# A change to a kernel

A Trainium2 kernel in raw Bass. Each change is traced through the code before it is run; then its result is given, and at the end why.

## The inputs

From the reference program:

~~~python
D_MODEL = 1024
BATCH = 1
SEQ = 256
DEPTH = 2
N_HEADS = 16
HEAD_DIM = D_MODEL // N_HEADS
N_MIXERS = 2
GRID_W = 64
NA_ROWS = 8
NA_COLS = 16
DIL_GROUPS = ((128, 1), (512, 4), (2048, 16))
N_GROUPS = len(DIL_GROUPS)
BAND_BLOCK = 128
D_FF = -(-8 * D_MODEL // (3 * 256)) * 256
RMS_EPS = 1e-6
NEG_INF = -1e30
N_A_LAYERS = (DEPTH + 1) // 2
N_B_LAYERS = DEPTH // 2
MEM_LEN = 256
EPS = 1e-6
N_NORMS = 8
D_FF_2 = 2816
RW_HEADS = 8
RW_HEAD_DIM = 64
RW_WIDTH = RW_HEADS * RW_HEAD_DIM
RW_DECAY_RANK = 64
RW_AAA_RANK = 64
RW_GATE_RANK = 128
RW_LN_EPS = 64e-5
RW_SIZES = (RW_WIDTH, RW_WIDTH, RW_WIDTH, RW_DECAY_RANK, RW_AAA_RANK, RW_GATE_RANK)
RW_IN = 3 * RW_WIDTH + RW_DECAY_RANK + RW_AAA_RANK + RW_GATE_RANK
RT_HEADS = 4
RT_KEY_DIM = 128
RT_VAL_DIM = 128
RT_WIDTH = RT_HEADS * RT_VAL_DIM
RT_CHUNK = 128
RT_ROPE_BASE = 10000.0
RT_SIZES = (RT_HEADS * RT_KEY_DIM, RT_HEADS * RT_KEY_DIM, RT_WIDTH, RT_WIDTH)
RT_IN = 2 * RT_HEADS * RT_KEY_DIM + 2 * RT_WIDTH
def setup_inputs(seed=0):
    out = dict(first_inputs(seed))
    for name, value in second_inputs(seed + 1).items():
        if name != "x":
            out[name + "_2"] = value
    return out
def setup_inputs(seed=0):
    import zlib
    import numpy as np
    out = dict(_drawn_inputs(seed))
    spreads = {}
    factors = {'mem_norm_g_2': 3.376,
     'rw_w2_2': 3.726,
     'rw_a0_2': 3.626,
     'rw_k_k_2': 2.827,
     'rw_ln_g_2': 6.831,
     'rw_ln_b_2': 6.542,
     'rt_gn_g_2': 6.495,
     'rt_gn_b_2': 6.355,
     'dsa_q_norm_g_2': 6.546,
     'dsa_kv_norm_g_2': 8.0,
     'sc_conv_b_2': 55.553}
    for name, (base, spread) in spreads.items():
        noise = np.random.default_rng([zlib.crc32(name.encode()), seed]).standard_normal(out[name].shape)
        drawn = base * np.exp(spread * noise) if base else spread * noise
        out[name] = __import__('jax').numpy.asarray(drawn.astype(out[name].dtype))
    for name, factor in factors.items():
        out[name] = (out[name] * factor).astype(out[name].dtype)
    return out
~~~

## The kernel

This version passes the check below. Parts that the changes do not touch are left out, as marked.

~~~python
from contextlib import ExitStack
import numpy as np
import concourse.bass as bass
from concourse import mybir
P = 128
D = 1024
T = 256
KT = D // P
FF = 2816
FT = FF // P
CHUNK = 2048
HEADS, HD = 16, 64
# ... lines 13 to 18 left out
AXX = mybir.AxisListType.X
# ... lines 20 to 60 left out
def build_program(nc, stages, wstream, xin, xtok, memin, memtok, vecs_d, gains_d, consts_d, rpb, small, out):
    NCH = n_chunks(stages)
    with ExitStack() as ctx:
        def sb(name, shape, dt=F32):
            return ctx.enter_context(nc.sbuf_tensor(name, shape, dt))
# ... lines 66 to 103 left out
        power = sb("power", [P, 4])
# ... lines 105 to 113 left out
        ident = cst[:, 0:128]
# ... lines 115 to 117 left out
        acc = [ctx.enter_context(nc.psum_tensor(f"acc{i}", [P, 512], F32)) for i in range(4)]
        pj = [ctx.enter_context(nc.psum_tensor(f"pj{i}", [P, 512], F32)) for i in range(3)]
        mb = ctx.enter_context(nc.psum_tensor("mb", [P, 512], F32))
        def v(name, k):
            return vecs[:, VCOL[name] + k:VCOL[name] + k + 1]
# ... lines 123 to 170 left out
        def mm3(o, slot, b, k_hi, k_lo, first, last, inc=None):
# ... lines 172 to 183 left out
        def tile_fm(bank, half, slot, hs=xh, ls=xl, off=0, lofs=0):
# ... lines 185 to 212 left out
        def link(dve, ins):
            n_v[0] += 1
            ins.then_inc(vchain, 1)
            dve.wait_ge(vchain, n_v[0])
# ... lines 217 to 224 left out
        def act_hi(act, g, gs, it, c):
# ... lines 226 to 229 left out
            nc.scalar.activation(whi[:, gs, :], raw[:, gs, :], ACT.Copy).then_inc(w_hi, 1)
# ... lines 231 to 262 left out
        def stats_pool(gp, tag, cols, c0):
            gp.wait_ge(*at(tag, "mv", 1))
            nc.gpsimd.tensor_tensor(cols, ss[:, c0:c0 + 2], power[:, 0:2], ALU.pow).then_inc(sg(tag, "rs"), 1)
        def post_pool(gp, tag):
            for t in range(2):
                gp.wait_ge(*at(tag, "mv", t + 1))
# ... lines 269 to 282 left out
        def pre_hi(act, tag, gain, perm, k):
# ... lines 284 to 286 left out
            nc.scalar.activation(xh[:, k, :] if not perm else perm_view(xh[:, k, :]),
                                 src if not perm else natural(src), ACT.Copy,
                                 scale=v(gain, k)).then_inc(sg(tag, "hi"), 1)
# ... lines 290 to 413 left out
        def proj_pe(pe, w, n, tiles):
            def body(c, g, gs, it, p, ps):
# ... lines 416 to 418 left out
                tiles(c, (gs - w.g) % 3, pj[ps], gs).then_inc(w_used, 1)
# ... lines 420 to 481 left out
        def attn_dve(dve, tag, units, u0, finish, after=lambda i: None, busy=()):
# ... lines 483 to 517 left out
        def attn_act(act, tag, units, u0, finish, after=lambda i: None):
# ... lines 519 to 549 left out
        def split_out(tag, perm, o_bank=o_bank):
# ... lines 551 to 554 left out
            def hi(grp):
                nc.scalar.activation(dst(AR[:, grp, :]), src(o_bank(grp)), ACT.Copy).then_inc(sg(tag, "oh"), 1)
# ... lines 557 to 564 left out
        def ffn(tag, s, nxt):
# ... lines 566 to 570 left out
            def pe_f(pe, w):
# ... lines 572 to 578 left out
            def dve_f(dve, w):
                def body(c, g, gs, it, p, ps):
                    dve.wait_ge(w_used, g + 1)
                    nc.vector.tensor_tensor(GU.rearrange("p (a t) -> p a t", a=2),
                                            pj[ps][:, :].rearrange("p (a t) -> p a t", a=2),
                                            rP[:, None, :].to_broadcast([P, 2, T]), ALU.mult).then_inc(pj_free, 1)
# ... lines 585 to 598 left out
            def act_f(act, w):
                def body(c, g, gs, it, p, ps):
# ... lines 601 to 605 left out
                    nc.scalar.activation(TH, GU[:, 0:T], ACT.Tanh, scale=0.5).then_inc(sg(tag, "th"), 1)
                    act.wait_ge(*at(tag, "m", c + 1))
                    nc.scalar.activation(AR[:, bass.ds(c, 1), :] if not isinstance(c, int) else AR[:, c, :],
                                         M, ACT.Copy).then_inc(sg(tag, "hi2"), 1)
# ... lines 610 to 621 left out
        def first_keys(w, mt):
            at_ = [0, 0, 0]
            def fill(pe, n, g=0):
# ... lines 625 to 629 left out
                for i in range(at_[0], at_[0] + n):
                    half, k = divmod(i, KT)
# ... lines 632 to 664 left out
        def mem_pool(gp, mt):
            gp.wait_ge(*at(mt, "mv", 1))
            nc.gpsimd.tensor_tensor(mem_rs, mn[:, 4:6], power[:, 0:2], ALU.pow).then_inc(sg(mt, "rs"), 1)
        def mixer(tag, kind, s, nxt):
# ... lines 669 to 687 left out
            def all_units(p0):
                us = [U for ps_ in range(4) for U in (na_units if na else dil_units)(ps_)]
# ... lines 690 to 692 left out
            def na_units(ps_):
                QB, KB, VB = QBs[ps_ % 2], KBs[ps_ % 2], VBs[ps_ % 2]
                heads = (slice(0, 64), slice(64, 128))
# ... lines 696 to 720 left out
            def pe_f(pe, w):
# ... lines 722 to 750 left out
            def dve_f(dve, w):
# ... lines 752 to 792 left out
            def act_f(act, w):
# ... lines 794 to 797 left out
            def load(sp):
# ... lines 799 to 805 left out
        def xattn(tag, kind, s, nxt):
            XH = 4
# ... lines 808 to 810 left out
            Q = take(XH, T)
# ... lines 812 to 821 left out
            def pe_f(pe, w):
# ... lines 823 to 839 left out
            def dve_f(dve, w):
# ... lines 841 to 858 left out
            def act_f(act, w):
# ... lines 860 to 863 left out
        def dsa(tag, kind, s, nxt):
# ... lines 865 to 871 left out
            U = take(4, T + 2)
# ... lines 873 to 902 left out
            def pe_f(pe, w):
# ... lines 904 to 924 left out
                for i in range(4):
                    last = nc.tensor.matmul(acc[0][:, i * P:(i + 1) * P], nt[:, 8 + i:9 + i].to_broadcast([P, P]),
                                            ident, start=True, stop=True)
# ... lines 928 to 969 left out
            def dve_f(dve, w):
# ... lines 971 to 1027 left out
                nc.vector.scalar_tensor_tensor(MBs, MBs, -1e30, CA, ALU.add, ALU.add).then_inc(S("mask"), 1)
# ... lines 1029 to 1037 left out
            def act_f(act, w):
                for c in range(9):
                    act_phase(act, w, 1, is_proj=True)
                    if c == 1:
                        act.wait_ge(pj_free, 3 + w.p)
                        for k in range(3):
                            nc.scalar.activation(C2[:, k, :], CQ[:, k, :], ACT.Square).then_inc(S("sq"), 1)
                act.wait_ge(S("q"), 3)
                for d, bank in ((QT[:, 0:2], acc[1]), (QT[:, 2:4], acc[2]), (QI[:, 0:2], acc[3]), (QI[:, 2:4], pj[0])):
                    nc.scalar.activation(d.rearrange("p a t -> p (a t)"), bank[:, :], ACT.Copy).then_inc(S("qc"), 1)
                nc.scalar.activation(CT.rearrange("p a t -> p (a t)"), mb[:, 0:T], ACT.Copy).then_inc(S("qc"), 1)
                act.wait_ge(S("ql"), 1)
                for b in range(4):
                    nc.scalar.activation(QL[:, 2 * b:2 * b + 2, :].rearrange("p a t -> p (a t)"), acc[b][:, :],
                                         ACT.Copy).then_inc(S("qlc"), 1)
# ... lines 1053 to 1059 left out
                def fin(grp):
                    nc.scalar.activation(OL[:, grp, :], o_bank(grp), ACT.Copy).then_inc(sg(tag, "od"), 1)
                attn_act(act, tag, units, 0, fin)
                act.wait_ge(S("cv"), 4)
                for k in range(4):
                    nc.scalar.activation(AR[:, 4 + k, :], hb[:, k, :], ACT.Copy).then_inc(S("oh"), 1)
# ... lines 1066 to 1072 left out
            def load(act):
# ... lines 1074 to 1077 left out
        def group_norm(dve, Y, n, sq, st, eps):
            m = Y.shape[1]
            link(dve, nc.vector.tensor_reduce(st[:, 0:m], Y, AXX, ALU.add))
            link(dve, nc.vector.tensor_scalar(st[:, 0:m], st[:, 0:m], 1.0 / n, None, ALU.mult))
            link(dve, nc.vector.tensor_tensor(Y, Y, st[:, 0:m].unsqueeze(2).to_broadcast([P, m, n]), ALU.subtract))
            link(dve, nc.vector.tensor_tensor(sq, Y, Y, ALU.mult))
            link(dve, nc.vector.tensor_reduce(st[:, m:2 * m], sq, AXX, ALU.add))
            link(dve, nc.vector.tensor_scalar(st[:, m:2 * m], st[:, m:2 * m], 1.0 / n, eps, ALU.mult, ALU.add))
            rsqrt(dve, st[:, 0:m], st[:, m:2 * m], m, st[:, 2 * m:3 * m], st[:, 3 * m:4 * m])
            return nc.vector.tensor_tensor(Y, Y, st[:, 0:m].unsqueeze(2).to_broadcast([P, m, n]), ALU.mult)
        def rwrt(tag, kind, s, nxt):
            RH, C = 8, 64
# ... lines 1090 to 1100 left out
            ART = f(0, 4, 2, 2, P)
            BT = f(2048, 4, T)
            KTt = f(3072, 4, T)
            Z = f(2048, 16, P)
            V = f(4096, 4, T)
            G = f(5120, 4, T)
            TM = f(6144, 3, 2, 512)
# ... lines 1108 to 1112 left out
            LEV = f(9728, 6, P)
            EC = f(10496, 4, 4)
            W1 = f(10560, 2, 512)
            YP = f(11584, 2, 512)
            AM = f(12608, 16, 4, P)
# ... lines 1118 to 1121 left out
            ZT = [Sb[:, a, :].rearrange("p (u n) -> p u n", n=P) for a in range(2)] + \
                 [PTb[:, a, :].rearrange("p (u n) -> p u n", n=P) for a in range(2)]
            ST = Sb[:, :, :].rearrange("p a (b h n) -> p (a b) h n", b=2, n=C)
# ... lines 1125 to 1141 left out
            YF = f(0, 4, T)
            rw_stat = AM[:, 8, 3, :]
# ... lines 1144 to 1147 left out
            def hrows(h):
                return slice(64 * (h % 2), 64 * (h % 2) + 64)
            def u4(bank):
                return bank[:, :].rearrange("p (a n) -> p a n", n=P)
            def pe_f(pe, w):
                tt = lambda t: slice(t * P, (t + 1) * P)
# ... lines 1154 to 1167 left out
                rb = [pj[0], pj[1], pj[2], mb]
# ... lines 1169 to 1182 left out
                for h in range(4):
                    for t in range(2):
                        last = nc.tensor.transpose(acc[2 + h // 2][:, (h % 2) * T + t * P:(h % 2) * T + (t + 1) * P],
                                                   O[:, t, h * P:(h + 1) * P], ident)
# ... lines 1187 to 1189 left out
                for i in range(4):
                    nc.tensor.matmul(pj[i // 2][:, (i % 2) * T:(i % 2 + 1) * T], WA2[0:64, i * P:(i + 1) * P],
# ... lines 1192 to 1200 left out
                for i in range(4):
                    last = nc.tensor.matmul((pj[2], mb)[i // 2][:, (i % 2) * T:(i % 2 + 1) * T], blk, KS[:, i, :],
                                            start=True, stop=True)
                last.then_inc(Sx("ss"), 1)
                for t in range(2):
                    if t == 0:
                        pe.wait_ge(Sx("lrd"), 6)
                    for i in range(4):
                        last = nc.tensor.transpose(acc[t][:, i * P:(i + 1) * P], V[:, i, tt(t)], ident)
# ... lines 1210 to 1217 left out
                for x, src in enumerate((BT, KTt)):
                    for t in range(2):
                        bank = (acc[0], acc[1], pj[0], pj[1])[2 * x + t]
                        for i in range(4):
                            last = nc.tensor.transpose(bank[:, i * P:(i + 1) * P], src[:, i, tt(t)], ident)
                        last.then_inc(Sx("tt"), 1)
                pe.wait_ge(Sx("bvd"), 1)
                ub = [acc[2], acc[3], pj[2], mb]
                for u in range(16):
                    t, h = divmod(u, 8)
                    rr = hrows(h)
                    if u >= 4:
                        pe.wait_ge(Sx("am"), u - 3)
                    ar = ART[rr, h // 2, t, :, :].rearrange("p a n -> p (a n)")
                    nc.tensor.matmul(ub[u % 4][:, 0:T], BT[rr, h // 2, tt(t)], ar, start=True, stop=True)
                    last = nc.tensor.matmul(ub[u % 4][:, T:2 * T], KTt[rr, h // 2, tt(t)], ar, start=True, stop=True)
                    last.then_inc(Sx("ap"), 1)
                pe.wait_ge(Sx("am"), 16)
                pe.wait_ge(Sx("ttc"), 4)
                for kind_, banks in ((2, (acc[0], acc[1])), (3, (pj[0], pj[1]))):
                    for u in range(16):
                        t, h = divmod(u, 8)
                        last = nc.tensor.matmul(banks[t][:, h * C:(h + 1) * C], AM[:, u, kind_, :],
# ... lines 1241 to 1314 stand in the diff
                pe.wait_ge(Sx("rdy"), 8)
                out_pe(pe, w, 8, 8, tag, "rdy", nxt, lambda pe, c: mem_pe(pe, nmt, c),
                       first_keys(w, nmt))
            def dve_f(dve, w):
                nc.vector.memset(Sb[:, 0, 0:1], 0.0)
                nc.vector.memset(Sb[:, 1, 0:1], 0.0).then_inc(Sx("pad"), 1)
                dve.wait_ge(Sx("pad"), 1)
                rw_dst = [R[:, i] for i in range(4)] + [K_[:, i] for i in range(4)] + [V[:, i] for i in range(4)] \
                    + [XWG[:, 0], XWG[:, 1]]
                for c in range(15):
                    dve.wait_ge(w_used, w.g + 1)
                    bank = pj[w.p % 3]
                    for half in range(2):
                        src = bank[:, half * T:(half + 1) * T]
                        i = 2 * c + half
# ... lines 1330 to 1333 left out
                        elif i < 12:
                            x = nc.vector.tensor_scalar(RV[:, half, (c - 4) * T:(c - 3) * T], src,
                                                        rsc[:, 2 + half:3 + half], None, ALU.mult)
                        elif i < 16:
                            x = nc.vector.tensor_tensor(RG[:, i - 12, :], src, rP[:, :], ALU.mult)
                        else:
# ... lines 1340 to 1343 left out
                            x = nc.vector.scalar_tensor_tensor(rw_dst[n], SH, v("mu", n), tp[:, 1:T + 1],
                                                               ALU.mult, ALU.add)
# ... lines 1346 to 1352 left out
                for n, i in enumerate((4, 5, 6, 7, 0, 1, 2, 3)):
                    if n:
                        dve.wait_ge(Sx("rot"), n)
                    X = (RQ if i < 4 else RK)[:, i % 4, :]
                    link(dve, nc.vector.tensor_tensor(M2, acc[i // 2][:, (i % 2) * T:(i % 2 + 1) * T], ROS, ALU.mult))
                    link(dve, nc.vector.tensor_tensor(X, X, ROC, ALU.mult))
                    nc.vector.tensor_tensor(X, X, M2, ALU.add).then_inc(Sx("rot"), 1)
                rb = [pj[0], pj[1], pj[2], mb]
# ... lines 1361 to 1367 left out
                group_norm(dve, O.rearrange("p t (h n) -> p (t h) n", n=P), P,
# ... lines 1369 to 1371 left out
                for h in range(4):
                    Y = O2[:, h // 2, (h % 2) * T:(h % 2 + 1) * T]
                    link(dve, nc.vector.tensor_scalar(Y, acc[2 + h // 2][:, (h % 2) * T:(h % 2 + 1) * T], v("gn_g", h),
                                                      v("gn_b", h), ALU.mult, ALU.add))
                    link(dve, nc.vector.scalar_tensor_tensor(TG[:, h, :], TG[:, h, :], 1.0, RG[:, h, :],
                                                             ALU.add, ALU.mult))
                    nc.vector.scalar_tensor_tensor(Y, TG[:, h, :], 0.5, Y, ALU.mult, ALU.mult)\
                        .then_inc(Sx("rend"), 1)
                for h in range(4):
                    dve.wait_ge(Sx("rhi"), h + 1)
                    Y = O2[:, h // 2, (h % 2) * T:(h % 2 + 1) * T]
                    nc.vector.tensor_tensor(AR[:, 12 + h, :], Y, AR[:, 4 + h, :].bitcast(F32), ALU.subtract)\
# ... lines 1384 to 1392 left out
                nc.vector.tensor_scalar(XWG[:, 1, :], XWG[:, 1, :], 0.5, 0.5, ALU.mult, ALU.add)\
                    .then_inc(Sx("lin"), 1)
                dve.wait_ge(Sx("ss"), 1)
                for b in range(2):
                    link(dve, nc.vector.tensor_scalar(SS[:, b * 512:(b + 1) * 512], (pj[2], mb)[b][:, :], 1e-24, None,
# ... lines 1398 to 1402 left out
                link(dve, nc.vector.tensor_scalar(LD, LD, 1.0, -0.5 * LAM, ALU.add, ALU.mult))
                link(dve, nc.vector.tensor_scalar(A, A, 0.5, 0.5, ALU.mult, ALU.add))
                for i in range(4):
                    link(dve, nc.vector.tensor_tensor_scan(out=L[:, i, :], data0=SCANM, data1=LD[:, i, :], initial=0.0,
                                                           op0=ALU.mult, op1=ALU.add))
                nc.vector.tensor_tensor(LD, L, LD, ALU.subtract).then_inc(Sx("L"), 1)
                for i in range(4):
                    link(dve, nc.vector.tensor_scalar(T1[:, i, :], A[:, i, :], -1.0, v("k_a", i), ALU.add, ALU.mult))
                link(dve, nc.vector.scalar_tensor_tensor(K_, T1, 1.0, K_, ALU.add, ALU.mult))
# ... lines 1412 to 1418 left out
                for t in range(2):
                    ts_ = slice(t * P, (t + 1) * P)
                    x = nc.vector.tensor_tensor(ART[:, :, t, 1, :], R[:, :, ts_], E1[:, :, ts_], ALU.mult)
                x.then_inc(Sx("tld"), 1)
                link(dve, nc.vector.tensor_copy(EC, E1.rearrange("p h (c n) -> p h c n", n=C)[:, :, :, C - 1]))
                nc.vector.tensor_tensor(BT, A, E2, ALU.mult).then_inc(Sx("tld"), 1)
                nc.vector.tensor_tensor(KTt, K_, E2, ALU.mult).then_inc(Sx("tld"), 1)
                for t in range(2):
                    ts_ = slice(t * P, (t + 1) * P)
                    x = nc.vector.scalar_tensor_tensor(ART[:, :, t, 0, :], KK[:, :, ts_], -1.0, LD[:, :, ts_],
# ... lines 1429 to 1432 left out
                    x = nc.vector.tensor_tensor(V[:, i, :], V[:, i, :], acc[2 + i // 2][:, (i % 2) * T:(i % 2 + 1) * T],
                                                ALU.mult)
                x.then_inc(Sx("bvd"), 1)
                ub = [acc[2], acc[3], pj[2], mb]
                dve.wait_ge(Sx("tld"), 4)
                dve.wait_ge(Sx("masks"), 32)
                for u in range(16):
# ... lines 1440 to 1479 stand in the diff
                    cr = slice(64 * half, 64 * half + 64)
                    if c:
                        dve.wait_ge(Sx("x"), c)
                        for odd in range(2):
                            hv = lambda a: a.rearrange("p (a b n) -> p a b n", b=2, n=C)[:, :, odd, :]
                            x = nc.vector.tensor_tensor(hv(X1[cr, :]), acc[odd][cr, 0:4 * C].rearrange(
                                "p (a n) -> p a n", n=C), hv(W1[cr, t, :]), ALU.add)
                        x.then_inc(Sx("X"), 1)
                    dve.wait_ge(Sx("up"), c + 1)
                    nc.vector.tensor_copy(Uv(t)[cr], acc[2][cr, :].rearrange("p (a n) -> p a n", n=P))\
                        .then_inc(Sx("U"), 1)
                    if c < 3:
                        dve.wait_ge(Sx("sp"), c + 1)
                        src = acc[3][:, 0:4 * C].rearrange("p (a n) -> p a n", n=C)
                        if c:
                            link(dve, nc.vector.tensor_tensor(ST[:, c, :, :], src, ST[:, c - 1, :, :], ALU.add))
                            src = ST[:, c, :, :]
# ... lines 1497 to 1520 stand in the diff
                    dve.wait_ge(Sx("rhi"), 5 + i)
                    nc.vector.tensor_tensor(AR[:, 8 + i, :], YF[:, i, :], AR[:, i, :].bitcast(F32), ALU.subtract)\
                        .then_inc(Sx("rdy"), 1)
                out_dve(dve, w, 8, lambda dve, c: mem_dve(dve, nmt, c))
            def act_f(act, w):
                for c in range(15):
                    act_phase(act, w, 1, is_proj=True)
                act.wait_ge(pj_free, 3 + w.p)
                fl = lambda a: a.rearrange("p a t -> p (a t)")
                nc.scalar.activation(fl(TG), fl(RG), ACT.Tanh, scale=0.5).then_inc(Sx("tg"), 1)
                nc.scalar.activation(XWG[:, 1, :], XWG[:, 1, :], ACT.Tanh, scale=0.5).then_inc(Sx("sxg"), 1)
                nc.scalar.activation(XWG[0:64, 0, :], XWG[0:64, 0, :], ACT.Tanh).then_inc(Sx("lin"), 2)
                for h in range(4):
                    act.wait_ge(Sx("rend"), h + 1)
                    nc.scalar.activation(AR[:, 4 + h, :], O2[:, h // 2, (h % 2) * T:(h % 2 + 1) * T], ACT.Copy)\
                        .then_inc(Sx("rhi"), 1)
                act.dma_start(AMASK, c_dram("amask")).then_inc(Sx("masks"), 16)
                act.dma_start(LEV.rearrange("p a n -> p (a n)"), c_dram("levels")).then_inc(Sx("masks"), 16)
                act.wait_ge(Sx("kk"), 4)
                nc.scalar.activation(KS, KK, ACT.Square).then_inc(Sx("kks"), 1)
                act.wait_ge(Sx("h0"), 1)
                act.wait_ge(Sx("lr"), 1)
                for dst, banks, off in ((LD, (pj[0], pj[1]), HW0), (A, (acc[0], acc[1]), HA0)):
                    for i in range(4):
                        x = nc.scalar.activation(dst[:, i, :], banks[i // 2][:, (i % 2) * T:(i % 2 + 1) * T], ACT.Tanh,
                                                 scale=0.5, bias=off[:, i:i + 1])
                    x.then_inc(Sx("lrd"), 2)
                for b in range(2):
                    nc.scalar.activation(fl(G[:, 2 * b:2 * b + 2, :]), acc[2 + b][:, :], ACT.Copy)\
                        .then_inc(Sx("lrd"), 1)
                for t in range(2):
                    act.wait_ge(Sx("vt"), t + 1)
                    nc.scalar.activation(TM[:, 2, t, :], acc[t][:, :], ACT.Copy).then_inc(Sx("vtc"), 1)
                act.wait_ge(Sx("L"), 1)
                nc.scalar.activation(fl(E1), fl(L), ACT.Exp).then_inc(Sx("e"), 1)
                nc.scalar.activation(fl(E2), fl(L), ACT.Exp, scale=-1.0).then_inc(Sx("e"), 1)
                nc.scalar.activation(fl(LD), fl(LD), ACT.Exp).then_inc(Sx("e"), 1)
                for n in range(4):
                    x, t = divmod(n, 2)
                    act.wait_ge(Sx("tt"), n + 1)
# ... lines 1561 to 1570 stand in the diff
                act.wait_ge(Sx("rdy"), 8)
                mem_load(act, nmt)
                out_act(act, w, s, 8, lambda act, c: mem_act(act, nmt, c))
            def load(act):
                for dst, src in ((DEC.rearrange("p a n -> p (a n)"), c_dram("decay")), (ROC, c_dram("rot_c")),
                                 (ROS, c_dram("rot_s")), (SCANM, c_dram("scan")), (SWP, c_dram("swap"))):
# ... lines 1577 to 1583 stand in the diff
            fns = from_stage[kind](f"s{s}", kind, s, f"s{s + 1}pre" if s + 1 < len(stages) else None)
            plan.append((s, kind, idx, fns))
        block = ctx.enter_context(nc.Block())
        def half_of(kind, idx):
            return 0.5 if kind == "ffn" and idx >= 2 else 1.0
        @block.sync
        def _(sp):
            sp.dma_start(vecs[:, :], vecs_d).then_inc(sem("in_vecs"), 16)
# ... lines 1592 to 1608 left out
            for i, (h, t) in enumerate(((0, 0), (0, 1), (1, 0), (1, 1))):
                sp.wait_ge(*at("end", "x", i + 1))
                hh = slice(h * 512, (h + 1) * 512)
# ... lines 1612 to 1614 left out
        def _(act):
            w = Walk()
            act.wait_ge(sem("power"), 1)
            nc.scalar.activation(rsc[:, 0:1], power[:, 0:1], ACT.Copy)
            act.wait_ge(sem("in_vecs"), 16)
            for i in range(2):
# ... lines 1621 to 1624 left out
                nc.scalar.activation(whi[:, i, :], raw[:, i, :], ACT.Copy).then_inc(w_hi, 1)
# ... lines 1626 to 1628 left out
            nc.scalar.activation(whi[:, 2, :], raw[:, 2, :], ACT.Copy).then_inc(w_hi, 1)
            for s, kind, idx, fns in plan:
                fns[2](act, w)
# ... lines 1632 to 1638 left out
        def _(dve):
# ... lines 1640 to 1651 left out
            for s, kind, idx, fns in plan:
                fns[1](dve, w)
# ... lines 1654 to 1658 left out
                post_dve(dve, w, f"s{s}post", half_of(kind, idx), nxt)
        @block.gpsimd
        def _(gp):
            nc.gpsimd.memset(power[:, :], -0.5).then_inc(sem("power"), 1)
            gp.wait_ge(sem("power"), 1)
            stats_pool(gp, "s0pre", rsc[:, 2:4], 8)
            for s, kind, idx, fns in plan:
                if kind == "dsa":
# ... lines 1667 to 1672 stand in the diff
                if s + 1 < len(plan):
                    stats_pool(gp, f"s{s + 1}pre", rsc[:, 2:4], 8)
        @block.tensor
        def _(pe):
            w = Walk()
            pe.wait_ge(sem("in_cst"), 16)
            split_tag.append("s0pre")
            after_chunk.append(lambda: bcast_pe(pe, "s0pre", rsc[:, 2:4]))
            for s, kind, idx, fns in plan:
                fns[0](pe, w)
                if s + 1 < len(plan):
                    split_tag.append(f"s{s + 1}pre")
def extra_tiles(kind, idx, w):
# ... lines 1686 to 1688 left out
    if kind == "rwrt":
# ... lines 1690 to 1706 left out
def qkv_tiles(W, heads):
    out = []
    for a, b in zip(heads[::2], heads[1::2]):
# ... lines 1710 to 1722 left out
def ffn_weights(idx, w):
    if idx < 2:
        return w["ffn_w_gate"][idx], w["ffn_w_up"][idx], w["ffn_w_down"][idx]
    l, j = divmod(idx - 2, 2)
    return w["ffn_w_gate_2"][l, j], w["ffn_w_up_2"][l, j], w["ffn_w_down_2"][l, j]
def out_weight(kind, idx, w):
    if kind == "ffn":
        return ffn_weights(idx, w)[2]
    return {"na": w["na_w_o"][0], "dil": w["dil_w_o"][0], "rwrt": w["ev_w_out_2"][0], "dsa": w["od_w_out_2"][0],
            "xa": w["xa_wo_2"][idx if kind == "xa" else 0]}[kind]
def host_arrays(stages, w):
    chunks = []
    for kind, idx in stages:
# ... lines 1736 to 1743 left out
    for kind, idx in STAGES:
        if kind == "ffn" and idx < 2:
            a = (w["norm_ffn_pre"][idx], w["norm_ffn_post"][idx])
        elif kind in ("na", "dil"):
            i = 0 if kind == "na" else 1
            a = (w["norm_mix_pre"][i], w["norm_mix_post"][i])
        else:
            l, j = {("ffn", 2): (0, 0), ("rwrt", 0): (0, 2), ("xa", 0): (0, 4), ("ffn", 3): (0, 6),
# ... lines 1752 to 1754 left out
    gains.update(mem_g=w["mem_norm_g_2"], mu=w["rw_mu_2"][0], w0=w["rw_w0_2"][0], a0=w["rw_a0_2"][0],
                 k_k=w["rw_k_k_2"][0], k_a=w["rw_k_a_2"][0], r_k=w["rw_r_k_2"][0], ln_g=w["rw_ln_g_2"][0],
                 ln_b=w["rw_ln_b_2"][0], gn_g=w["rt_gn_g_2"][0], gn_b=w["rt_gn_b_2"][0],
# ... lines 1758 to 1775 left out
def const_tables():
    f = np.float32
    i = np.arange(P)
    c = {"ident": np.eye(P), "ones": np.ones((P, P)), "blk": (i[:, None] // 64 == i[None] // 64) * 1.0,
# ... lines 1780 to 1787 left out
    for t in range(2):
        tq = tok[t * P:(t + 1) * P]
        d = np.abs(tq[:, None] - tok[None])
        own = d[:, t * P:(t + 1) * P]
        same = lambda m: (tq[:, None] - tq[None]) % m == 0
        dist[:, t, :T] = np.where(d <= 64, d, 1e32)
        dist[:, t, T:T + P] = np.where(same(4), own, 1e32)
        dist[:, t, T + P:] = np.where(same(16), own, 1e32)
# ... lines 1796 to 1835 left out
~~~

## The check

Each version is built for the chip and then run in the instruction-level simulator with its race detector on. The run must end, and the outputs must be finite and agree with the reference within bounds. A version can fail by a data race, a semaphore race, a deadlock, NaN or inf, wrong values, a read of memory that it has not written, or a refusal by the build. The simulator fills memory that was never written with NaN and refuses most reads of bytes that still belong to an earlier tile.

## Change 1, to the kernel above

~~~diff
--- before.py
+++ after.py
@@ -1241,74 +1241,93 @@
                                                 TM[:, 2, t, h * C:(h + 1) * C], start=True, stop=True)
                     last.then_inc(Sx("wy"), 1)
                 zb = [acc[2], acc[3], pj[2], mb]
-                for lv in range(6):
+                za = [acc[0], acc[1], pj[0], pj[1]]
+                def turned(g):
+                    for j in range(4):
+                        last = nc.tensor.transpose(zb[g][:, j * P:(j + 1) * P], Z[:, 4 * g + j, :], ident)
+                    last.then_inc(Sx("ZTp"), 1)
+                for g in range(4):
+                    pe.wait_ge(Sx("zi"), g + 1)
+                    turned(g)
+                for lv in range(1, 6):
+                    n = 4 * (lv - 1)
                     for g in range(4):
-                        pe.wait_ge(Sx("E"), 4 * lv + g + 1)
-                        pe.wait_ge(Sx("zt"), 4 * lv + g + 1)
-                        if lv:
-                            pe.wait_ge(Sx("zn"), 4 * (lv - 1) + g + 1)
+                        pe.wait_ge(Sx("E"), n + g + 1)
+                        pe.wait_ge(Sx("zt"), n + g + 1)
                         for j in range(4):
-                            u = 4 * g + j
-                            last = nc.tensor.matmul(zb[g][:, j * P:(j + 1) * P], AM[:, u, 2, :], ZT[g][:, j, :],
+                            last = nc.tensor.matmul(zb[g][:, j * P:(j + 1) * P], AM[:, 4 * g + j, 2, :], ZT[g][:, j, :],
                                                     start=True, stop=True)
                         last.then_inc(Sx("Qp"), 1)
                     for g in range(4):
-                        pe.wait_ge(Sx("Q"), 4 * lv + g + 1)
-                        if lv == 0 and g == 0:
-                            pe.wait_ge(Sx("wyc"), 4)
-                        za = (acc[0], acc[1], pj[0], pj[1])[g]
+                        pe.wait_ge(Sx("Q"), n + g + 1)
+                        if lv == 1:
+                            pe.wait_ge(Sx("wyc"), g + 1)
+                        else:
+                            pe.wait_ge(Sx("zn"), n - 4 + g + 1)
                         for j in range(4):
-                            u = 4 * g + j
-                            last = nc.tensor.matmul(za[:, j * P:(j + 1) * P], AM[:, u, 3, :], Z[:, u, :],
-                                                    start=True, stop=True)
+                            last = nc.tensor.matmul(za[g][:, j * P:(j + 1) * P], AM[:, 4 * g + j, 3, :],
+                                                    Z[:, 4 * g + j, :], start=True, stop=True)
                         last.then_inc(Sx("Zp"), 1)
-                        if lv < 5:
-                            for j in range(4):
-                                u = 4 * g + j
-                                last = nc.tensor.matmul(zb[g][:, j * P:(j + 1) * P], Z[:, u, :], AM[:, u, 3, :],
-                                                        start=True, stop=True)
-                            last.then_inc(Sx("ZTp"), 1)
-                pe.wait_ge(Sx("zn"), 24)
+                    if lv < 5:
+                        for g in range(4):
+                            pe.wait_ge(Sx("zn"), n + g + 1)
+                            turned(g)
+                pe.wait_ge(Sx("zn"), 20)
                 yb = [pj[0], pj[1], pj[2], mb]
+                def hcol(h):
+                    return slice((h // 2) * C, (h // 2 + 1) * C)
+                def own(t, h):
+                    return AM[:, 4 * t + h // 2, 2, (h % 2) * C:(h % 2 + 1) * C]
+                def from_state(c, first):
+                    t, half = divmod(c, 2)
+                    cr = slice(64 * half, 64 * half + 64)
+                    for h in range(RH):
+                        last = nc.tensor.matmul(yb[2 * t + h % 2][cr, hcol(h)], ART[hrows(h), h // 2, t, 1, cr],
+                                                ST[hrows(h), c - 1, h // 2, :], start=first and h < 2, stop=True,
+                                                skip_group_check=True)
+                    return last
+                def from_own(t, heads, first):
+                    for h in heads:
+                        last = nc.tensor.matmul(yb[2 * t + h % 2][:, hcol(h)], AM[:, 8 * t + h, 1, :], own(t, h),
+                                                start=first and h < 2, stop=True, skip_group_check=True)
+                    return last
                 for c in range(4):
                     t, half = divmod(c, 2)
                     cr = slice(64 * half, 64 * half + 64)
                     if c:
                         pe.wait_ge(Sx("S"), c)
                         for h in range(RH):
-                            nc.tensor.matmul(acc[h % 2][cr, (h // 2) * C:(h // 2 + 1) * C],
-                                             ART[hrows(h), h // 2, t, 0, cr], ST[hrows(h), c - 1, h // 2, :],
-                                             start=True, stop=True)
+                            last = nc.tensor.matmul(acc[h % 2][cr, hcol(h)], ART[hrows(h), h // 2, t, 0, cr],
+                                                    ST[hrows(h), c - 1, h // 2, :], start=True, stop=True)
+                        last.then_inc(Sx("x"), 1)
+                    if c < 3:
                         for h in range(RH):
-                            last = nc.tensor.matmul(yb[2 * t + h % 2][cr, (h // 2) * C:(h // 2 + 1) * C],
-                                                    ART[hrows(h), h // 2, t, 1, cr], ST[hrows(h), c - 1, h // 2, :],
-                                                    start=True, stop=True)
-                        last.then_inc(Sx("x"), 1)
+                            nc.tensor.matmul(acc[3][hrows(h), hcol(h)], TM[cr, 1, t, h * C:(h + 1) * C],
+                                             TM[cr, 2, t, h * C:(h + 1) * C], start=h < 2, stop=False,
+                                             skip_group_check=True)
+                    else:
+                        from_state(1, False).then_inc(Sx("y"), 1)
+                    if c:
                         pe.wait_ge(Sx("X"), c)
                     for h in range(RH):
                         last = nc.tensor.matmul(acc[2][cr, h * C:(h + 1) * C], Z[cr, 8 * t + h, cr],
                                                 X1[cr, h * C:(h + 1) * C] if c else W1[cr, 0, h * C:(h + 1) * C],
                                                 start=True, stop=True)
                     last.then_inc(Sx("up"), 1)
+                    if c > 1:
+                        from_state(c, True)
                     pe.wait_ge(Sx("U"), c + 1)
                     if c < 3:
                         for h in range(RH):
-                            o = acc[3][hrows(h), (h // 2) * C:(h // 2 + 1) * C]
-                            nc.tensor.matmul(o, TM[cr, 0, t, h * C:(h + 1) * C],
-                                             AM[cr, 4 * t + h // 2, 2, (h % 2) * C:(h % 2 + 1) * C],
-                                             start=True, stop=False)
-                            last = nc.tensor.matmul(o, TM[cr, 1, t, h * C:(h + 1) * C],
-                                                    TM[cr, 2, t, h * C:(h + 1) * C], start=False, stop=True)
+                            last = nc.tensor.matmul(acc[3][hrows(h), hcol(h)], TM[cr, 0, t, h * C:(h + 1) * C],
+                                                    own(t, h)[cr], start=False, stop=True, skip_group_check=True)
                         last.then_inc(Sx("sp"), 1)
+                    if c in (1, 2):
+                        from_own(0, range(4 * (c - 1), 4 * c), c == 1)
+                from_own(1, range(RH), False).then_inc(Sx("y"), 1)
                 for t in range(2):
-                    for h in range(RH):
-                        last = nc.tensor.matmul(acc[t][:, h * C:(h + 1) * C], AM[:, 8 * t + h, 1, :],
-                                                AM[:, 4 * t + h // 2, 2, (h % 2) * C:(h % 2 + 1) * C],
-                                                start=True, stop=True)
-                last.then_inc(Sx("y2"), 1)
-                pe.wait_ge(Sx("ygn"), 1)
-                for i in range(4):
-                    for t in range(2):
+                    pe.wait_ge(Sx("ygn"), t + 1)
+                    for i in range(4):
                         last = nc.tensor.transpose(acc[2 + i // 2][:, (i % 2) * T + t * P:(i % 2) * T + (t + 1) * P],
                                                    YP[:, t, i * P:(i + 1) * P], ident)
                 last.then_inc(Sx("yt"), 1)
@@ -1440,40 +1459,34 @@
                     dve.wait_ge(Sx("ap"), u + 1)
                     nc.vector.tensor_tensor(AM[:, u].rearrange("p a n -> p (a n)"), ub[u % 4][:, :], AMASK, ALU.mult)\
                         .then_inc(Sx("am"), 1)
+                for g in range(4):
+                    nc.vector.tensor_tensor(Z[:, 4 * g:4 * g + 4, :], AM[:, 4 * g:4 * g + 4, 0, :],
+                                            LEV[:, 0, None, :].to_broadcast([P, 4, P]), ALU.mult).then_inc(Sx("zm"), 1)
+                for g in range(4):
+                    dve.wait_ge(Sx("zm"), g + 1)
+                    nc.vector.tensor_tensor(Z[:, 4 * g:4 * g + 4, :], Z[:, 4 * g:4 * g + 4, :],
+                                            ident[:, None, :].to_broadcast([P, 4, P]), ALU.add).then_inc(Sx("zi"), 1)
+                def level(lv, g):
+                    nc.vector.tensor_tensor(AM[:, 4 * g:4 * g + 4, 2, :], AM[:, 4 * g:4 * g + 4, 0, :],
+                                            LEV[:, lv, None, :].to_broadcast([P, 4, P]), ALU.mult).then_inc(Sx("E"), 1)
+                za = [acc[0], acc[1], pj[0], pj[1]]
                 dve.wait_ge(Sx("wy"), 2)
-                for x_, banks in ((W1, (acc[0], acc[1])), (YP, (pj[0], pj[1]))):
-                    for t in range(2):
-                        nc.vector.tensor_copy(x_[:, t, :], banks[t][:, :]).then_inc(Sx("wyc"), 1)
-                dve.wait_ge(Sx("am"), 16)
                 for g in range(4):
-                    nc.vector.tensor_copy(Z[:, 4 * g:4 * g + 4, :], ident[:, None, :].to_broadcast([P, 4, P]))\
-                        .then_inc(Sx("zi"), 1)
-                    nc.vector.tensor_copy(ZT[g], ident[:, None, :].to_broadcast([P, 4, P])).then_inc(Sx("zt"), 1)
-                zb = [acc[2], acc[3], pj[2], mb]
+                    level(1, g)
+                for g in range(4):
+                    nc.vector.tensor_copy((W1, YP)[g // 2][:, g % 2, :], za[g][:, :]).then_inc(Sx("wyc"), 1)
                 dve.wait_ge(Sx("zi"), 4)
-                for lv in range(6):
+                for lv in range(1, 6):
+                    n = 4 * (lv - 1)
                     for g in range(4):
                         us = slice(4 * g, 4 * g + 4)
-                        if lv == 0:
-                            nc.vector.tensor_tensor(AM[:, us, 2, :], AM[:, us, 0, :],
-                                                    LEV[:, lv, None, :].to_broadcast([P, 4, P]), ALU.mult)\
-                                .then_inc(Sx("E"), 1)
-                    for g in range(4):
-                        us = slice(4 * g, 4 * g + 4)
-                        dve.wait_ge(Sx("Zp"), 4 * lv + g + 1)
+                        dve.wait_ge(Sx("Zp"), n + g + 1)
+                        if lv > 1:
+                            dve.wait_ge(Sx("zn"), n - 4 + g + 1)
+                        nc.vector.tensor_tensor(Z[:, us, :], Z[:, us, :], u4(za[g]), ALU.add).then_inc(Sx("zn"), 1)
                         if lv < 5:
-                            dve.wait_ge(Sx("ZTp"), 4 * lv + g + 1)
-                        nc.vector.tensor_tensor(Z[:, us, :], Z[:, us, :],
-                                                u4((acc[0], acc[1], pj[0], pj[1])[g]), ALU.add).then_inc(Sx("zn"), 1)
-                        if lv < 5:
-                            nc.vector.tensor_tensor(ZT[g], ZT[g], u4(zb[g]), ALU.add).then_inc(Sx("zt"), 1)
-                            nc.vector.tensor_tensor(AM[:, us, 2, :], AM[:, us, 0, :],
-                                                    LEV[:, lv + 1, None, :].to_broadcast([P, 4, P]), ALU.mult)\
-                                .then_inc(Sx("E"), 1)
-                    dve.wait_ge(Sx("zn"), 4 * lv + 4)
-                    if lv < 5:
-                        dve.wait_ge(Sx("zt"), 4 * lv + 8)
-                        dve.wait_ge(Sx("E"), 4 * lv + 8)
+                            level(lv + 1, g)
+                dve.wait_ge(Sx("zn"), 20)
                 Uv = lambda t: AM[:, 4 * t:4 * t + 4, 2, :]
                 for c in range(4):
                     t, half = divmod(c, 2)
@@ -1497,24 +1510,32 @@
                         nc.vector.tensor_tensor(ST[:, c, :, :], src, EC[:, :, c:c + 1].to_broadcast([P, 4, C]),
                                                 ALU.mult).then_inc(Sx("S"), 1)
                         dve.wait_ge(Sx("S"), c + 1)
-                dve.wait_ge(Sx("y2"), 1)
                 yb = [pj[0], pj[1], pj[2], mb]
+                heads = lambda a: a.rearrange("p (h n) -> p h n", n=C)
+                spread = lambda a: a.unsqueeze(2).to_broadcast([P, RH, C])
+                stat = [[rw_stat[:, 32 * t + 8 * i:32 * t + 8 * i + 8] for i in range(4)] for t in range(2)]
                 for t in range(2):
-                    link(dve, nc.vector.tensor_tensor(YP[:, t, :], YP[:, t, :], acc[t][:, :], ALU.add))
-                for t in range(2):
-                    rr = slice(64, 128) if t == 0 else slice(0, 128)
+                    dve.wait_ge(Sx("y"), t + 1)
                     for odd in range(2):
                         hv = lambda a: a.rearrange("p (a b n) -> p a b n", b=2, n=C)[:, :, odd, :]
-                        link(dve, nc.vector.tensor_tensor(hv(YP[rr, t, :]), hv(YP[rr, t, :]),
-                                                          yb[2 * t + odd][rr, 0:4 * C].rearrange("p (a n) -> p a n", n=C),
-                                                          ALU.add))
-                group_norm(dve, YP.rearrange("p t (h n) -> p (t h) n", n=C), C,
-                           W1.rearrange("p t (h n) -> p (t h) n", n=C), rw_stat, 64e-5).then_inc(Sx("ygn"), 1)
-                dve.wait_ge(Sx("yt"), 1)
+                        x = nc.vector.tensor_tensor(hv(YP[:, t, :]), hv(YP[:, t, :]),
+                                                    yb[2 * t + odd][:, 0:4 * C].rearrange("p (a n) -> p a n", n=C), ALU.add)
+                    link(dve, x)
+                    link(dve, nc.vector.tensor_reduce(stat[t][0], heads(YP[:, t, :]), AXX, ALU.add))
+                    nc.vector.scalar_tensor_tensor(heads(YP[:, t, :]), spread(stat[t][0]), -1.0 / C, heads(YP[:, t, :]),
+                                                   ALU.mult, ALU.add).then_inc(Sx("yc"), 1)
+                for t in range(2):
+                    dve.wait_ge(Sx("yq"), t + 1)
+                    link(dve, nc.vector.tensor_reduce(stat[t][1], heads(W1[:, t, :]), AXX, ALU.add))
+                    nc.vector.tensor_scalar(stat[t][2], stat[t][1], 1.0 / C, 64e-5, ALU.mult, ALU.add)\
+                        .then_inc(Sx("yv"), 1)
+                for t in range(2):
+                    dve.wait_ge(Sx("yr"), t + 1)
+                    nc.vector.tensor_tensor(heads(YP[:, t, :]), heads(YP[:, t, :]), spread(stat[t][3]), ALU.mult)\
+                        .then_inc(Sx("ygn"), 1)
                 for i in range(4):
                     Y = YF[:, i, :]
-                    link(dve, nc.vector.tensor_scalar(Y, acc[2 + i // 2][:, (i % 2) * T:(i % 2 + 1) * T], v("ln_g", i),
-                                                      v("ln_b", i), ALU.mult, ALU.add))
+                    dve.wait_ge(Sx("yl"), i + 1)
                     link(dve, nc.vector.tensor_tensor(Y, Y, V[:, i, :], ALU.add))
                     nc.vector.tensor_tensor(Y, Y, G[:, i, :], ALU.mult).then_inc(Sx("yf"), 1)
                 for i in range(4):
@@ -1561,10 +1582,24 @@
                     nc.scalar.activation(TM[:, x, t, :], (acc[0], acc[1], pj[0], pj[1])[n][:, :], ACT.Copy)\
                         .then_inc(Sx("ttc"), 1)
                 zb = [acc[2], acc[3], pj[2], mb]
-                for lv in range(6):
+                def turned(lv):
                     for g in range(4):
-                        act.wait_ge(Sx("Qp"), 4 * lv + g + 1)
+                        act.wait_ge(Sx("ZTp"), 4 * lv + g + 1)
+                        nc.scalar.activation(ZT[g], u4(zb[g]), ACT.Copy).then_inc(Sx("zt"), 1)
+                turned(0)
+                for lv in range(1, 6):
+                    for g in range(4):
+                        act.wait_ge(Sx("Qp"), 4 * (lv - 1) + g + 1)
                         nc.scalar.activation(AM[:, 4 * g:4 * g + 4, 3, :], u4(zb[g]), ACT.Copy).then_inc(Sx("Q"), 1)
+                    if lv < 5:
+                        turned(lv)
+                for t in range(2):
+                    act.wait_ge(Sx("yc"), t + 1)
+                    nc.scalar.activation(W1[:, t, :], YP[:, t, :], ACT.Square).then_inc(Sx("yq"), 1)
+                act.wait_ge(Sx("yt"), 1)
+                for i in range(4):
+                    nc.scalar.activation(YF[:, i, :], acc[2 + i // 2][:, (i % 2) * T:(i % 2 + 1) * T], ACT.Identity,
+                                         scale=v("ln_g", i), bias=v("ln_b", i)).then_inc(Sx("yl"), 1)
                 for i in range(4):
                     act.wait_ge(Sx("yf"), i + 1)
                     nc.scalar.activation(AR[:, i, :], YF[:, i, :], ACT.Copy).then_inc(Sx("rhi"), 1)
@@ -1577,7 +1612,12 @@
                     act.dma_start(dst, src).then_inc(Sx("ld"), 16)
                 act.dma_start(WA2, small[:, SCOL["wa2"][0]:SCOL["wa2"][0] + 512]).then_inc(Sx("ld"), 16)
                 act.dma_start(G2, small[:, SCOL["g2"][0]:SCOL["g2"][0] + 512]).then_inc(Sx("ld"), 16)
-            return pe_f, dve_f, act_f, load
+            def pool_f(gp):
+                for t in range(2):
+                    gp.wait_ge(Sx("yv"), t + 1)
+                    nc.gpsimd.tensor_tensor(rw_stat[:, 32 * t + 24:32 * t + 32], rw_stat[:, 32 * t + 16:32 * t + 24],
+                                            power[:, 0:1].to_broadcast([P, RH]), ALU.pow).then_inc(Sx("yr"), 1)
+            return pe_f, dve_f, act_f, load, pool_f
         from_stage = {"ffn": lambda tag, k, s, nxt: ffn(tag, s, nxt), "na": mixer, "dil": mixer, "xa": xattn, "dsa": dsa, "rwrt": rwrt}
         plan = []
         for s, (kind, idx) in enumerate(stages):
@@ -1667,6 +1707,8 @@
                     gp.wait_ge(sem(f"s{s}_mv"), 1)
                     nc.gpsimd.tensor_tensor(nt[:, 8:12], nt[:, 0:4], power[:, 0:4], ALU.pow)\
                         .then_inc(sem(f"s{s}_rs"), 1)
+                if kind == "rwrt":
+                    fns[4](gp)
                 if kind in ("dsa", "rwrt"):
                     mem_pool(gp, f"s{s + 1}m")
                 post_pool(gp, f"s{s}post")
~~~

### Trace

1. Hunks in order.
- PE: the level 0 products are replaced by transposes of Z into zb (acc[2], acc[3], pj[2], mb; semaphore ZTp). Levels 1..5 use Qp and Zp with za (acc[0], acc[1], pj[0], pj[1]). The state loop gets `from_state` and `from_own`, accumulating in yb (pj[0], pj[1], pj[2], mb). `y` replaces `y2`, and `ygn` now counts to 2.
- DVE, solve: Z is built from AM slot 0 and LEV (`zm`, `zi`). `level` writes AM slot 2 (`E`). The `wyc` copies are moved. The ZT writes and `dve.wait_ge(Sx("am"), 16)` are removed.
- DVE, end: a normalisation per t with `y`, `yc`, `yq`, `yv`, `yr`, `ygn`, `yl`; the stats are in rw_stat.
- ACT: ZT copies (`zt`), Q copies, Square into W1, Identity into YF.
- Pool: `pool_f` does pow on rw_stat (`yr`), called through `fns[4](gp)`.

2. Z bytes. Z is `f(2048, 16, P)`, columns 2048..4095, which is BT (2048..3071) plus KTt (3072..4095). Is Z overwritten while PE still reads those? The DVE loop ends after `dve.wait_ge(Sx("ap"), u + 1)` with u=15, so all 16 pairs of BT/KTt matmuls are done. The transposes of BT and KTt are earlier on PE, and the Trainium skill's TensorE page says matmuls start and complete in program order. The `wy` matmuls read only AM and TM. The overwrite is ordered.

3. AM slot 0 into Z. Writer: `nc.vector.tensor_tensor(AM[:, u]..., ub[u % 4][:, :], AMASK, ALU.mult).then_inc(Sx("am"), 1)`, u=0..15. Reader, directly after on DVE: `nc.vector.tensor_tensor(Z[:, 4 * g:4 * g + 4, :], AM[:, 4 * g:4 * g + 4, 0, :], ...)`. The old code had `dve.wait_ge(Sx("am"), 16)` before its readers of slot 0. Does another wait cover them?
- PE before unit u waits `am` for `u - 3` when u >= 4. For u=15 that is am >= 12. So DVE's wait for ap=16 implies units 0..11 complete.
- g=0 reads units 0..3, g=1 reads 4..7, g=2 reads 8..11: covered.
- g=3 reads units 12..15, whose increments are am=13..16. PE waits am 16 only after issuing ap 16, and DVE sees that only through `wy` 2, which it waits for after both Z loops. Nothing between unit 12..15's writes and the g=3 read waits for them.
So the g=3 read is a same-engine read after write without a semaphore.

4. Does the queue order close it? The Trainium skill's VectorE page says that the DRAIN does not make a same-engine read after write safe and that the compiler treats it as needing a semaphore. It also reports that one intervening DVE op removed the staleness measured on silicon; here three `zm` operations lie between, so real values may well be right. The race detector judges ordering, however. The surrounding code waits on its own DVE increments even at a distance: `dve.wait_ge(Sx("zm"), g + 1)` at g=0 follows three unrelated `zm` operations, and `dve.wait_ge(Sx("zn"), n - 4 + g + 1)` spans several. The missing am wait stands as an unordered pair.

5. Z second pass. `zm` g+1 is waited before each in-place add. PE waits `zi` g+1 before `turned(g)`; at g=0 that is 1, at g=3 it is 4. zb banks were last read by the am products, and PE waited am 16. This part holds.

6. Level loop. lv=1, n=0: PE waits E g+1 and zt g+1. zt comes from ACT after ZTp, so zb[g] has been read before Qp overwrites it. Q is waited before Zp; za is free by `wyc` g+1. lv=3, n=8: E 9..12, zt 9..12, zn 5..8 before za is reused. lv=5, n=16: E 17..20, zt 17..20, zn 13..16. E is produced 4 at level 1 and 4 more for lv+1=2..5, total 20; zt 5·4=20; zn 20. `level(lv + 1, g)` overwrites slot 2 after Zp, which follows Qp on PE. ACT rewrites slot 3 after Qp, which follows the previous Zp. No deadlock and no overwrite.

7. `level(1, g)` reads slot 0 of units 12..15 after `wy` 2, which follows PE's am 16 wait. This later reader is ordered, unlike the one in step 3.

8. State loop. acc[3] for c: `start=h < 2` clears rows 0..63 for h=0 and 64..127 for h=1; the other heads find clear bits. PE has waited S c, after DVE's read of acc[3]. At c=1 `from_own(0, 0..3, True)` starts pj[0] and pj[1]; c=2 adds heads 4..7; at c=3 `from_state(1, False)` adds on rows 64..127 and posts y=1. For t=1 `from_state(2, True)` starts rows 0..63 and `from_state(3, True)` rows 64..127; `from_own(1, ...)` accumulates, y=2. Cleared quadrants are disjoint, so no partial sum is lost. DVE reads pj[0], pj[1] after y=1, when PE writes only pj[2], mb.

9. End part. yc precedes Square into W1, whose old readers are done by then. yq, yv, yr, ygn each run 1, 2 with one producer. rw_stat uses columns 0..63 of AM[:, 8, 3, :], which PE no longer reads after zn 20. The Pool's operands are SBUF. YF (columns 0..1023) overlaps ART, written only after `yt`, which follows the last ART matmul. Transposes into acc[2], acc[3] follow ygn, after U and S.

10. Sb and PTb as ZT are now written by ACT after ZTp; their earlier users are partly left out, so nothing is decided there. `wyc` copies and W1/YP reads are carried through PE's waits.

11. Weighing: every counted chain closes except step 3. The removed `dve.wait_ge(Sx("am"), 16)` leaves units 12..15 written and read on DVE with no wait, on every schedule. The forecast is a data race reported at the fourth `zm` operation. The doubt is whether the detector accepts the three intervening DVE operations as ordering.

Verdict before the run: it fails with a data race (chance of passing: 23 in 100).

### Result

The version failed with a data race.

~~~text
RaceCondition: Single-core race (core 0)
READ(F0_50) without proper synchronization with prior op WRITE(F0_50) which is DVE instruction #1076, but this READ is only synchronized with DVE instructions through #1074.
Prior Instruction I-4331 : DVE TensorTensor wait:S[s5_ap]>=14 out=[dt.float32@F0_50_set+19264:[[21312, 128], [1, 512]]] in=[dt.float32@acc3_set:[[512, 128], [1, 512]], dt.float32@F0_50_set+9216:[[21312, 128], [1, 512]]] op=AluOpType.mult  update:S[s5_am]++1
Current Instruction I-4339 : DVE TensorTensor out=[dt.float32@F0_50_set+3584:[[21312, 128], [1, 512]]] in=[dt.float32@F0_50_set+18752:[[21312, 128], [512, 4], [1, 128]], dt.float32@F0_50_set+9728:[[21312, 128], [0, 4], [1, 128]]] op=AluOpType.mult  update:S[s5_zm]++1
~~~

## Trying a fix

Step 3 found this fault. The prior write `wait:S[s5_ap]>=14` at +19264 is unit 13; the current read at +18752 covers units 12..15 for `zm` at g=3. A repair must supply a per-group wait on `am` before each read, in place of the removed one.

~~~diff
--- before.py
+++ after.py
@@ -1461,4 +1461,5 @@
                         .then_inc(Sx("am"), 1)
                 for g in range(4):
+                    dve.wait_ge(Sx("am"), 4 * g + 4)
                     nc.vector.tensor_tensor(Z[:, 4 * g:4 * g + 4, :], AM[:, 4 * g:4 * g + 4, 0, :],
                                             LEV[:, 0, None, :].to_broadcast([P, 4, P]), ALU.mult).then_inc(Sx("zm"), 1)
~~~

Unit u raises `am` to u + 1, so `4 * g + 4` covers every unit that group g reads, 16 at g=3. All sixteen increments come from DVE instructions issued earlier, so the wait cannot deadlock. The later chains over `zt`, `Q`, `zn`, `y` and `ygn` close when recounted. The remaining risk is a second race in them, or in left-out lines such as the earlier users of `Sb` and `PTb`, which this one hid. Chance of passing: 85 in 100.

The patched version passed the check.

The run confirms that the wait on `am` cures the fault for the check and that the later chains raise no report there; the patched version was not run on a chip. "A repair must supply a per-group wait" is too strong: groups 0 to 2 were already covered, so a wait for 16 before the g=3 read would do. The patch gives up no part of the change. No other place needed mending. By the pages the patch only quiets the check, because DVE operations already stand between the writes and the read.

## Why change 1 failed

The deciding rule comes from the message: a DVE read needs a wait that covers the earlier DVE write, directly or through another engine's waits, or an explicit drain between the two. The Trainium skill's VectorE page agrees that DRAIN does not make such a read safe. Before the change, `dve.wait_ge(Sx("wy"), 2)`, which follows PE's wait for `am` 16, and `dve.wait_ge(Sx("am"), 16)` both stood before the first slot 0 read.

The same page reports that one intervening DVE op removed the staleness. Three `zm` multiplies stand between unit 15 and the read, so a chip is likely unharmed; not run there.

On a chip. Only the checker objects to this; by the code and the pages no harm to the result on a chip follows (not run).

The trace in hindsight. The forecast was right. Step 3 decided it: `am` 12 at u=15, units 12 to 15 uncovered, the g=3 read named. The result settles the doubt in steps 4 and 11: intervening DVE operations do not count as ordering for the detector. The last sentence of step 8 is false as worded: after `y` reaches 1, PE also writes acc[2] for `up`, and later acc[2] and acc[3] with the transposes. This is harmless, because none of these is a bank that DVE reads for `y` 1. The part of step 10 on `Sb` and `PTb` rested on left-out lines and decided nothing. No second fault showed. The patched version keeps the level loop and state loop that steps 6 and 8 closed.

To carry over. When a change moves a DVE read ahead of a wait or deletes that wait, recompute which of the same engine's earlier writes the remaining waits prove complete, element by element. Here a ring of four banks proved all but the last four units.
